# A change to a kernel

A Trainium2 kernel in raw Bass. Each change is traced through the code before it is run; then its result is given, and at the end why.

## The inputs

From the reference program:

~~~python
D_MODEL = 1024
BATCH = 1
SEQ = 512
DEPTH = 1
CHUNK = 64
EPS = 1e-6
A_HEADS = 8
A_HEAD_DIM = 64
A_WIDTH = A_HEADS * A_HEAD_DIM
A_LEFT_CHUNKS = 8
A_MAX_REL = 128
B_HEADS = 8
B_KEY_DIM = 64
B_VAL_DIM = 64
B_KWIDTH = B_HEADS * B_KEY_DIM
B_VWIDTH = B_HEADS * B_VAL_DIM
C_HEADS = 8
C_Q_RANK = 256
C_KV_RANK = 128
C_NOPE = 64
C_ROPE = 32
C_V = 64
C_WIDTH = C_HEADS * C_V
C_QBLOCK = 128
ROPE_BASE = 10000.0
N_BRANCH = 3
BRANCH_WIDTH = 512
D_FF = 4 * D_MODEL
IN_SPLIT_SIZES = (A_WIDTH, A_WIDTH, A_WIDTH,
                  B_KWIDTH, B_KWIDTH, B_VWIDTH, B_VWIDTH,
                  C_Q_RANK, C_KV_RANK, C_ROPE,
                  N_BRANCH * D_MODEL)
IN_COLS = sum(IN_SPLIT_SIZES)
DEPTH_2 = 2
Q_BLOCK = 128
N_MIXERS = 2
SB_HEADS = 16
SB_HEAD_DIM = D_MODEL // SB_HEADS
DIFF_HEADS = 8
DIFF_HEAD_DIM = D_MODEL // (2 * DIFF_HEADS)
DIFF_V_DIM = 2 * DIFF_HEAD_DIM
ROPE_THETA = 500000.0
ROT_DIM = DIFF_HEAD_DIM // 4
D_FF_2 = -(-8 * D_MODEL // (3 * 256)) * 256
def setup_inputs(seed=0):
    out = dict(first_inputs(seed))
    for name, value in second_inputs(seed + 1).items():
        if name != "x":
            out[name + "_2"] = value
    return out
def setup_inputs(seed=0):
    import zlib
    import numpy as np
    out = dict(_drawn_inputs(seed))
    spreads = {}
    factors = {'rel_bias': 3.809,
     'mla_q_norm_g': 8.0,
     'mla_kv_norm_g': 7.627,
     'attn_norm_2': 3.023,
     'q_norm_2': 8.0,
     'k_norm_2': 8.0,
     'lambda_q1_2': 4.648,
     'lambda_k1_2': 3.596,
     'lambda_q2_2': 3.644,
     'lambda_k2_2': 8.0,
     'sub_norm_2': 28.834,
     'ffn_norm_2': 3.21}
    for name, (base, spread) in spreads.items():
        noise = np.random.default_rng([zlib.crc32(name.encode()), seed]).standard_normal(out[name].shape)
        drawn = base * np.exp(spread * noise) if base else spread * noise
        out[name] = __import__('jax').numpy.asarray(drawn.astype(out[name].dtype))
    for name, factor in factors.items():
        out[name] = (out[name] * factor).astype(out[name].dtype)
    return out
~~~

## The kernel

This version passes the check below. Parts that the changes do not touch are left out, as marked.

~~~python
from contextlib import ExitStack
import numpy as np
import concourse.bass as bass
from concourse import mybir
ALU = mybir.AluOpType
ACT = mybir.ActivationFunctionType
F32 = mybir.dt.float32
F32R = mybir.dt.float32r
U32 = mybir.dt.uint32
I32 = mybir.dt.int32
AX = mybir.AxisListType.X
P = 128
# ... lines 13 to 121 left out
        self.chunks, self.banks = [], []
# ... lines 123 to 151 left out
    def banks(self):
        return ((4, 5), (6, 7))[self.v % 2]
# ... lines 154 to 171 left out
ATTN = {
# ... lines 173 to 194 left out
DIFF = (Diff(0), Diff(1))
# ... lines 196 to 205 left out
class Plan:
    def __init__(self):
        self.steps, self.chunks, self.later, self.brought, self.lows = [], [], [], set(), []
        self.banks, self.turn, self.ups = (0, 1, 2, 3), 0, []
# ... lines 210 to 228 left out
    def defer(self, n, *step):
        self.later.append([n, step])
        self.later.sort(key=lambda d: d[0])
# ... lines 232 to 241 left out
            self.turn += 1
    def lead(self, units, a, b):
        for u in units:
            self.place(u)
            for j in range(u.n):
                rest = self.due()
                if b == u.nk:
                    first = self.split(units[0].chunks[0] + 2)
                    rest = first + self.ready(u, j) + (self.low() if j else []) + rest
                else:
                    rest = self.low() + rest
                yield [("mm", u, 0, j * u.nk + a, j * u.nk + b)], rest
    def ready(self, u, j):
        steps = (self.split(u.chunks[0] + 2) if j == u.n - 1 else []) + [("ev", u, j)]
        if u.ev == "out" and u.arg["norm"] is not None:
            self.defer(1, "ev_low", u, j)
        if u.ev == "up" and u.arg["n"] == 2:
            self.defer(2 if u.arg["m"] < 4 else 1000, "merge", u.arg["m"] + j)
        if u.arg.get("ship"):
            self.defer(max(2, 10 - 2 * (u.arg["m"] + j)), "ship", u, j)
        if u.ev in ("bq", "bg", "gate"):
            self.defer(1, "sig2", u)
            self.defer(2, "sig3", u)
        if u.ev in ("bq", "bg"):
            self.defer(3, "ev2", u)
        return steps
    def gated(self, u):
        if u.ev == "fgate":
            self.defer(1, "ev3", u)
    def heads(self, u):
        self.defer(1, "dn_rope", u)
        for tt in range(4):
            self.defer((1, 1, 2, 3)[tt], "dn_sq", u, tt)
            self.defer((2, 2, 3, 4)[tt], "dn_sum", u, tt)
            self.defer((6, 6, 7, 7)[tt], "dn_mul", u, tt)
            self.defer(9 + tt, "dt", u, tt)
        self.defer(5, "dn_root", u)
    def dense(self, units, more=None, crossed=False, hold=0):
        n, order, held = 0, [], []
        for u in units:
            if u.kind == "win":
                pieces = [(k, 0, 0) for k in range(7)]
            elif u.kind == "rows":
                pieces = [(0, j * u.nk + k, j * u.nk + k + 2) for j in range(u.n) for k in range(0, u.nk, 2)]
            else:
                pieces = [(i, a, a + 2) for i in range(4) for a in range(0, 8, 2)]
            order += [(u, piece) for piece in pieces]
        if crossed:
            order = order[:3] + order[4:6] + order[3:4] + order[6:]
        for u, piece in order:
            tick, extra = self.low() + self.due(), (more or {}).get(n, [])
            n += 1
            if u.kind == "win":
                yield [("wp", u, piece[0])], self.seven(u, piece[0]) + tick + extra
                continue
            self.place(u)
            if u.kind == "rows" and piece[2] % u.nk == 0:
                steps = self.ready(u, piece[2] // u.nk - 1)
                if n <= hold:
                    held.append(steps.pop())
                    tick += steps + extra
                else:
                    self.gated(u)
                    tick += steps[:-1] + extra + steps[-1:]
            else:
                tick += extra
            if held and n > hold:
                tick.append(held.pop(0))
                self.gated(tick[-1][1])
            if u.halved(piece[1] // u.nk) and piece[2] % u.nk:
                tick += [("ev_half", u), ("ship_half", u)]
            if u.kind == "cols" and piece[2] == 8:
                if piece[0] == 3:
                    tick.append(("ev", u))
                    if u.ev == "dq":
                        self.heads(u)
                tick += self.split(u.chunks[piece[0]] + 2)
            yield [("mm", u, *piece)], tick
        rest = self.due(True)
        if rest:
# ... lines 322 to 333 stand in the diff
            first += [("wq", self.wins[u.v + 2]), ("ws", self.wins[u.v + 2])]
        if k == 6:
            self.defer(1, "wc", u, 4)
            if u.ev == "gate":
                self.defer(1, "wsig", u, 0)
                self.defer(2, "wsig", u, 1)
                self.defer(3, "wf", u, 0)
                self.defer(4, "wf", u, 1)
            else:
                for t in range(2):
                    self.defer(1 + t, "wf", u, t)
                    self.defer(1 + t, "wf_hi", u, t)
                    self.defer(2 + t, "wf_lo", u, t)
        return first
    def preparation(self, v, stage, wins, tick):
        more, w = {}, wins[0].v
        last_up = self.last_up[stage]
        def put(n, *step):
            more.setdefault(n, []).append(step)
        put(tick + 3, "wq", wins[0])
        for m in range(8):
            put(tick + 4 + m, "hn", v, stage, m)
        for k in range(4):
            put(tick + 12, "t_sum", stage, k)
            put(tick + 15 + 2 * k, "t_hi", stage, k)
            put(tick + 22 + k, "t_lo", stage, k)
        put(tick + 12, "ws", wins[0])
        for i in range(3):
            put(33 + i, "b_hi", stage, i, last_up)
            put(34 + i, "b_lo", stage, i)
        put(37, "wq", wins[1])
        put(37, "ws", wins[1])
        put(31, "wo_hi", 7 * w)
        put(32, "wo_lo", 7 * w)
        put(32, "wo_hi", 7 * w + 1)
        put(33, "wo_lo", 7 * w + 1)
        put(36, "wo_hi", 7 * w + 2)
        return more
    def run(self, ticks):
        for t in ticks:
            for part in t:
                self.steps.extend(part)
    def attn(self, a):
        for n in range(a.nt + a.o + 2):
            yield [("at", a, n)]
    def diff(self, d):
        for n in range(23):
            yield ([("df_soft", d, n - 1)] if d.g and 1 <= n < 17 else []) + [("df", d, n)]
            h = d.since(n, 1)
            if h is not None:
                yield [("df_norm", d, h)]
            if d.g == 0 and n < 16:
                yield [("df_soft", d, n)]
    def sb(self, g):
        for s in range(15):
            yield [("sb", g, s)]
    def hgrn(self):
        for _ in range(2):
            yield []
        for p in range(4):
            yield [("h_turn", p)]
        for tt in range(4):
            yield [("h_decay", tt)] + {2: [("h_sum", 0)], 3: [("h_part", 0, 1)]}.get(tt, [])
        exps = [(p, lv) for p in range(4) for lv in (1, 2, 3, 7, 4, 5, 6)]
        ends = []
        yield [("h_zero",), ("h_part", 0, 2), ("h_exp", *exps.pop(0))]
        yield [("h_weigh", 0, 1), ("h_part", 0, 3), ("h_exp", *exps.pop(0))]
        weigh = [(0, 2)]
        for p in range(4):
            for lv in range(8):
                tick = [("h_weigh", *w) for w in weigh]
                weigh = []
                part = {1: (p, 4), 2: (p, 5), 3: (p, 6), 4: (p + 1, 1), 5: (p + 1, 2), 7: (p + 1, 3)}.get(lv)
                if part is not None and part[0] < 4:
                    tick.append(("h_part", *part))
                if lv == 3 and p < 3:
                    tick.append(("h_sum", p + 1))
                if ends:
                    tick.append(ends.pop(0))
                if lv < 7:
# ... lines 414 to 430 left out
    def mla(self):
# ... lines 432 to 444 left out
        second, a = steps(1), ATTN["C0"]
        for i, tick in enumerate(self.attn(a)):
            yield tick + (second.pop(0) if i >= a.nt else [])
        yield from second
# ... lines 449 to 464 left out
    def make(self):
# ... lines 466 to 564 left out
        self.steps += [("first", 0), ("first", 1), ("open", 0, 0), ("open", 0, 1)]
        self.steps += [("first", m) for m in range(2, 7)] + [("open", 1, 0), ("first", 7), ("open", 1, 1)]
# ... lines 567 to 571 left out
        self.banks = (0, 1, 6, 7)
        self.run(self.dense(uA[8:]))
        self.banks = (2, 3)
# ... lines 575 to 578 left out
        self.banks = (0, 1)
        recurrence = list(self.hgrn())
        self.run(interleave(self.dense(uGA), iter(recurrence[:-4]), 44 / 48, False))
        self.banks = (0, 1, 4, 5)
        self.run(self.dense(uC, {2 + 2 * i: t for i, t in enumerate(recurrence[-4:])}))
        self.banks = (2, 3)
        self.run(interleave(self.dense(uGB), self.mla(), 85 / 48))
        self.banks = (0, 1, 2, 3)
# ... lines 587 to 595 left out
        self.banks = (0, 1, 6, 7)
        self.run(self.dense(uv[0]))
        self.add("sb_mask")
        self.banks = (2, 3)
        first, second = list(self.sb(0)), list(self.sb(1))
        self.run(spaced(self.dense(uq[1][:3] + uk[1][:3]), first[:13], SB_GAPS[0]))
        self.banks = (2, 3, 0, 5)
        self.run(self.dense(uv[1], {1: first[13], 4: first[14], 14: second[0]}))
        self.banks = (2, 3)
        self.run(spaced(self.dense(uq[1][3:] + uk[1][3:] + uoS[0]), second[1:], SB_GAPS[1]))
        self.banks = (0, 1, 2, 3)
# ... lines 607 to 609 left out
        for u, banks in zip(ud[0], ((0, 1, 2, 3), (4, 5, 0, 1), (2, 3, 0, 1))):
# ... lines 611 to 613 left out
        made, first, second = list(self.dense(ud[0] + ud[1], roots(4, True))), list(self.diff(DIFF[0])), list(self.diff(DIFF[1]))
        self.run(made[:44])
        self.run(interleave(iter(made[44:92]), iter(first), 43 / 48))
        self.run(interleave(iter(made[92:]), iter(second[:2]), 2 / 4))
        self.banks, self.turn = (2, 3), 0
        self.run(interleave(self.dense(uoD[0]), iter(second[2:21]), 19 / 16))
        self.banks, self.turn = (2, 3, 0, 1), 0
        ahead = uoD[1][:2]
        tail = [(steps, []) for steps in second[21:]]
# ... lines 623 to 628 left out
    def count(self):
# ... lines 630 to 632 left out
        for step in self.steps:
# ... lines 634 to 648 left out
            elif step[0] == "ev":
                u = step[1]
                for j in step[2:] or range(u.n):
# ... lines 652 to 656 left out
                    elif u.ev in ("bq", "bg", "gate"):
                        act += 1
                    elif u.ev == "bf":
                        pass
                    elif u.ev in ("vcopy", "c", "dq"):
                        act, dve = act + j % 2, dve + 1 - j % 2
                    elif u.ev == "fgate":
# ... lines 664 to 673 left out
            elif step[0] == "bf":
# ... lines 675 to 679 left out
            elif step[0] in ("ev2", "ev3"):
                dve += 1
                step[1].dve[0] = dve
            elif step[0] == "ev_half":
# ... lines 684 to 697 left out
SEMS = """pos gain con con2 x0 x1 x2 x3 bias xr0 xr1 xr2 xr3 cw out raw0 raw1
# ... lines 699 to 709 left out
    hn t_s t_hi t_lo b_hi b_lo wq0 wq1 w_s wo_hi wo_lo w_mm w_cp w_c w_sig w_f""".split()
class Once:
    def __init__(self, e, S):
        self.e, self.S, self.seen = e, S, {}
    def wait_ge(self, name, n):
        if n > self.seen.get(name, 0):
            self.seen[name] = n
            self.e.wait_ge(self.S[name], n)
# ... lines 718 to 742 left out
        self.ps = ctx.enter_context(nc.psum_tensor("ps", [P, 8 * T], F32))
        self.bank = [self.ps[:, i * T:(i + 1) * T] for i in range(8)]
# ... lines 745 to 912 left out
def later_half(ap, lv):
    return halves(ap, lv)[:, :, 1, :]
def before_middle(ap, lv):
    half = 64 >> lv
    return halves(ap, lv)[:, :, 0, half - 1:half].to_broadcast([P, T // (2 * half), half])
def tensor_program(pe, S, B, plan):
    at = Once(pe, S)
    emptied = {}
    ident = B.const("ident")
    def empty(bank):
        for name, n in emptied.get(bank, ()):
            at.wait_ge(name, n)
        return B.bank[bank]
    def transposes(bank, ins, rows=P):
        for i, a in enumerate(ins):
            last = pe.transpose(bank[0:rows, i * P:(i + 1) * P], a, ident)
        return last
    def begin():
        at.wait_ge("su_w", 1)
        zero = B.W[8]
        for _ in range(5):
            pe.matmul(B.bank[7][:, 0:384], zero[:, 0:P], zero[:, 0:384], start=True, stop=True)
    def mm_rows(u, a, b):
        j, hi, lo = a // u.nk, *B.chunk(u, 0)
        opened = u.chunks[0] < 2 and b <= 2
        at.wait_ge(*(("w_open", u.chunks[0] + 1) if opened else ("w_hi", u.chunks[0] + 1)))
        cs = slice(j * P, (j + 1) * P)
        if a % u.nk == 0:
            empty(u.banks[j])
        out = B.bank[u.banks[j]][:]
        ks = range(a % u.nk, a % u.nk + b - a)
        for k in ks:
            at.wait_ge(*src_ready(plan, u.src, k)[0])
            pe.matmul(out, hi[:, k, cs], B.tile(u.src, k)[0], start=k == 0, stop=False)
        at.wait_ge(*(("w_open_lo", u.chunks[0] + 1) if opened else ("w_lo", u.chunks[0] + 1)))
        for k in ks:
            pe.matmul(out, lo[:, k, cs], B.tile(u.src, k)[0], start=False, stop=False)
        for k in ks:
            at.wait_ge(*src_ready(plan, u.src, k)[1])
            last = pe.matmul(out, hi[:, k, cs], B.tile(u.src, k)[1], start=False, stop=k == u.nk - 1)
        if b % u.nk == 0:
            last.then_inc(S["mm"], 1)
            emptied[u.banks[j]] = plan.freed(u, j)
    def mm_cols(u, i, a, b):
        hi, lo = B.chunk(u, i)
        at.wait_ge("w_hi", u.chunks[i] + 1)
        at.wait_ge("w_lo", u.chunks[i] + 1)
        for n in range(a, b):
            kk, tt = n // 4, n % 4
            k = 2 * i + kk
            if k == 0:
                empty(u.banks[tt])
            out = B.bank[u.banks[tt]][:, 0:u.ncol]
            high, low = src_ready(plan, u.src, k)
            ts = slice(k * T + tt * P, k * T + tt * P + P)
            at.wait_ge(*high)
            pe.matmul(out, B.hh[:, ts], hi[:, kk, :], start=k == 0, stop=False)
            pe.matmul(out, B.hh[:, ts], lo[:, kk, :], start=False, stop=False)
            at.wait_ge(*low)
            last = pe.matmul(out, B.hl[:, ts], hi[:, kk, :], start=False, stop=k == 7)
            if k == 7:
                last.then_inc(S["mm"], 1)
                emptied[u.banks[tt]] = plan.freed(u, tt)
        if b == 8 and i < 3:
            last.then_inc(S["mm"], 1)
    def mm_half(u, a, b):
        j, half, hi, lo = a // u.nk, a % u.nk // 2, *B.chunk(u, 0)
        at.wait_ge("w_hi", u.chunks[0] + 1)
        at.wait_ge("w_lo", u.chunks[0] + 1)
        cs, ts = slice(j * P, (j + 1) * P), slice(256 * half, 256 * half + 256)
        empty(u.half_bank(j, half))
        out = B.bank[u.half_bank(j, half)][:, ts]
        for k in range(u.nk):
            high, low = src_ready(plan, u.src, k)
            at.wait_ge(*high)
            at.wait_ge(*low)
            pe.matmul(out, hi[:, k, cs], B.tile(u.src, k)[0][:, ts], start=k == 0, stop=False)
            pe.matmul(out, lo[:, k, cs], B.tile(u.src, k)[0][:, ts], start=False, stop=False)
            last = pe.matmul(out, hi[:, k, cs], B.tile(u.src, k)[1][:, ts], start=False, stop=k == u.nk - 1)
        last.then_inc(S["mm"], 1)
    def seven(u, k):
        i, (p, q), half = u.product(k), u.banks(), u.v % 2
        if k == 0:
            empty(p)
        elif k == 2:
            empty(q)
        elif k == 4:
            at.wait_ge("w_c", 4 * u.v + 1)
        elif k == 5:
            empty(3)
        elif k == 6:
            at.wait_ge("w_c", 4 * u.v + 2)
        first, second = slice(0, 256), slice(256, 512)
        out = {0: B.bank[p][:, second], 2: B.bank[q][:, first], 3: B.bank[q][:, second],
               5: B.bank[3][:, second if half else first]}.get(k, B.bank[p][:, first])
        (hi, lo), (high, low), name = B.operand(i), B.tokens(PRODUCTS[k][1]), PRODUCTS[k][1]
        ready = TOKEN_ORDER.index(name) + 1 + 3 * u.stage if name in TOKEN_ORDER else TOKEN_SUMS.index(name) + 1 + 4 * u.stage
        at.wait_ge("wo_hi", i + 1)
        at.wait_ge("b_hi" if name in TOKEN_ORDER else "t_hi", ready)
        for n in range(4):
            pe.matmul(out, hi[:, n, :], high[:, n, :], start=n == 0 and k not in (4, 6), stop=False, skip_group_check=True)
        at.wait_ge("b_lo" if name in TOKEN_ORDER else "t_lo", ready)
        for n in range(4):
            pe.matmul(out, hi[:, n, :], low[:, n, :], start=False, stop=False, skip_group_check=True)
        at.wait_ge("wo_lo", i + 1)
        for n in range(4):
            last = pe.matmul(out, lo[:, n, :], high[:, n, :], start=False, stop=n == 3, skip_group_check=True)
        last.then_inc(S["w_mm"], 1)
        if k == 5:
            emptied[3] = (("w_c", 4 * u.v + 3),)
        elif k == 6:
            emptied[p], emptied[q] = (("w_c", 4 * u.v + 4),), (("w_cp", 2 * u.v + 2),)
    def mm(u, i, a, b):
        if u.kind == "rows" and u.halved(a // u.nk):
            mm_half(u, a, b)
        elif u.kind == "rows":
            mm_rows(u, a, b)
        else:
            mm_cols(u, i, a, b)
    def stat(v):
        bank, ones = empty(7), B.const("onesD")
        at.wait_ge("con", 16)
        at.wait_ge("n_add", 7 * v + 7)
        pe.matmul(bank[:], ones, B.W[0][:], start=True, stop=True).then_inc(S["n_st"], 1)
        emptied[7] = (("n_r", 2 * v + 1),)
        if v == 2:
            bank = empty(6)
            at.wait_ge("fin_add", 7)
            pe.matmul(bank[:], ones, B.fin(0), start=True, stop=True).then_inc(S["fin_st"], 1)
            emptied[6] = (("fin_t", 1),)
    def column(v):
        bank = empty(6)
        at.wait_ge(*root_ready(H_OF_NORM[v]))
        for tt in range(4):
            last = pe.matmul(bank[:, tt:tt + 1], B.W[8][:, tt * P:(tt + 1) * P], ident[:, 0:1], start=True, stop=True)
        last.then_inc(S["n_ct"], 1)
        emptied[6] = (("n_c", COLUMN_OF[v] + 1),)
    def attn_scores(a, i):
        p, qt, hf = a.where(i)
        nk, qs = (qt + 1) * P, slice(qt * P, (qt + 1) * P)
        b = a.X[i % len(a.X)]
        bank = empty(b)
        if a.name == "A":
            for name, n in plan.freed(plan.uA[p], 0) + plan.freed(plan.uA[4 + p], 0):
                at.wait_ge(name, n)
            rr = slice(64 * hf, 64 * hf + 64)
            q, k = B.f4("F0")[rr, p, :], B.f4("F2")[rr, p, :]
        else:
            g, h = int(a.name[1]), 2 * p + hf
            at.wait_ge("c_kta" if h % 2 else "c_ktd", 4 * g + 3 + h // 2)
            q, k = (B.F[f][0:96, h * T:(h + 1) * T] for f in C_HEADS[g])
        pe.matmul(bank[:, 0:nk], q[:, qs], k[:, 0:nk], start=True, stop=True).then_inc(S["at_s"], 1)
        emptied[b] = (("at_b" if a.name == "A" else "at_e", a.i(i)),)
    def attn_turn(a, i):
        b = a.TB[i % len(a.TB)]
        bank = empty(b)
        w = B.W[a.P1[i % 4]]
        at.wait_ge("at_w", a.i(i))
        transposes(bank, [w[:, kt * P:(kt + 1) * P] for kt in range(a.where(i)[1] + 1)]).then_inc(S["at_t"], 1)
        emptied[b] = (("at_p", a.i(i)),)
    def attn_product(a, p):
        bank = empty(7)
        at.wait_ge("at_p", a.i(8 * p + 7))
        for kt in range(4):
            for hf in range(2):
                if a.name == "A":
                    v = B.f4("F3")[:, kt, p * P + 64 * hf:p * P + 64 * hf + 64]
                    at.wait_ge(*plan.freed(plan.uA[8], kt)[0])
                else:
                    g = int(a.name[1])
                    v = B.c_value()[:, kt, 4 * g + 2 * p + hf, :]
                    at.wait_ge("c_kd", 4 * g + 4)
                last = pe.matmul(bank[64 * hf:64 * hf + 64, kt * P:T], v, B.f4(a.to(8 * p + hf))[:, kt, kt * P:T],
                                 start=kt == 0, stop=kt == 3, skip_group_check=True)
        last.then_inc(S["at_o"], 1)
        emptied[7] = (("at_yh", a.pair(p)), ("at_yl", a.pair(p)))
    def attn(a, n):
        if n < a.nt:
            if a.name != "A":
                attn_scores(a, n)
            elif n % 2 == 0:
# ... lines 1094 to 1100 left out
    def diff_scores(d, i):
        h, qt = i // 4, i % 4
        nk, b = (qt + 1) * P, d.X(i)
        two = [empty(b), empty(b + 1)]
# ... lines 1105 to 1113 left out
    def diff_turn(d, i):
        bank = empty(6)
# ... lines 1116 to 1119 left out
    def diff_product(d, h):
        pt, uv = B.f4(d.PT[h]), plan.ud[d.g][2]
        bank = empty(7)
# ... lines 1123 to 1138 left out
    def diff_norm(d, h):
        bank = empty(d.ms(h))
# ... lines 1141 to 1143 left out
    def h_turn(p):
        bank = empty(6)
# ... lines 1146 to 1149 left out
    def h_decay(tt):
        b = 4 + tt % 2
        bank = empty(b)
# ... lines 1153 to 1156 left out
    def h_sum(p):
        bank = empty(6)
# ... lines 1159 to 1163 left out
    def h_state(p):
        two = [empty(b) for b in h_pair(p, 7)]
# ... lines 1166 to 1178 left out
    def h_score(p, lv):
        two = [empty(b) for b in h_pair(p, lv)]
# ... lines 1181 to 1197 left out
    def h_carry(p):
        two = [empty(b) for b in H_OUT]
# ... lines 1200 to 1229 left out
    def c_turn(j):
        bank = empty((6, 1)[j % 2])
# ... lines 1232 to 1236 left out
    def c_q(g, tt):
        b = C_BANKS[tt % 3]
        bank = empty(b)
# ... lines 1240 to 1247 left out
    def c_heads(g, h, n, name):
        b = (6, 1)[h % 2]
        bank = empty(b)
# ... lines 1251 to 1257 left out
    def c_kv(g, tt):
        b = C_BANKS[tt % 3]
        bank = empty(b)
# ... lines 1261 to 1268 left out
    def sb_turn(g, s):
        v, _, qts = sb_item(g, s)
        w = B.sb_beta(v)
        two = [empty(SB_T[g] + hf) for hf in range(2)]
# ... lines 1273 to 1278 left out
    def sb_product(g, s):
        v, p, qts = sb_item(g, s)
        b, turned, v4 = SB_O[p % 2], B.sb_turned(v), B.f4("F8" if g else "F3")
        if s % 3 == 0:
            empty(b)
# ... lines 1284 to 1295 left out
    def sb_scores(g, s):
        q, k = (B.f4(f) for f in (("F4", "F6") if g else ("F0", "F2")))
        v, p, qts = sb_item(g, s)
        two = [empty(SB_X[g] + hf) for hf in range(2)]
# ... lines 1300 to 1318 left out
    def dt(u, h):
        n = u.arg["at"]
        bank = empty(6)
# ... lines 1322 to 1332 left out
def scalar_program(act, S, B, plan, load_table, gains):
    at = Once(act, S)
# ... lines 1335 to 1347 left out
    def split(n):
# ... lines 1349 to 1352 left out
        act.copy(B.wh[s][:, 0:nk * ncol], B.raw[s][:, 0:nk * ncol]).then_inc(S["w_hi"], 1)
    def open_part(n, i):
        cs = open_columns(i)
        at.wait_ge(f"raw{n}", 16)
        act.copy(B.wh[n][:, cs], B.raw[n][:, cs]).then_inc(S["w_hi" if i else "w_open"], 1)
    def first(m):
# ... lines 1359 to 1384 left out
    def merge(m):
# ... lines 1386 to 1388 left out
        act.copy(B.tile(("merged", 1), m)[0], B.xt(m)).then_inc(S["h_hi"], 1)
    def ev(u, *js):
        if u.ev in ("bq", "bg", "gate", "fgate"):
            return sigmoid(u)
        for j in js or range(u.n):
# ... lines 1394 to 1396 left out
                at.wait_ge("n_c", COLUMN_OF[NORM_OF_H[u.src[1]]] + 1)
                at.wait_ge("mm", u.done[j])
                act.mul(B.F[to][:, j * T:(j + 1) * T], bank[:], B.column(u.src[1])[:, j:j + 1]).then_inc(S["ev_a"], 1)
            elif u.ev == "c" and j % 2:
                at.wait_ge("n_c", 1)
                at.wait_ge("mm", u.done[j])
                act.mul(B.F["F4"][:, j * 416:(j + 1) * 416], bank[:, 0:416], B.column(0)[:, j:j + 1]).then_inc(S["ev_a"], 1)
            elif u.ev == "relu2":
                n = u.arg["tile"]
                at.wait_ge("ev_d", u.dve[j])
                if n >= 4:
                    at.wait_ge("f_hi", n - 3)
                    at.wait_ge("f_lo", n - 3)
                act.activation(B.W[4 + n % 4][:], B.W[n % 4][:], ACT.Square).then_inc(S["ev_a"], 1)
                at.wait_ge("ev_a", u.act[j])
                high(u, 4 + n % 4)
            elif u.ev == "fup":
                at.wait_ge("ev_d", u.dve[0])
                high(u, u.arg["wk"])
            elif u.ev == "out" and u.arg["norm"] is not None:
                at.wait_ge("ev_d", u.dve[j])
                normed_high(u.arg["norm"], u.arg["m"] + j)
    def ev_low(u, j):
        squares(u.arg["norm"], u.arg["m"] + j)
    def high(u, w):
        js = slice(u.arg["j"] * T, (u.arg["j"] + 1) * T)
        act.copy(B.pair(("f", u.arg["f"]))[0][:, js], B.W[w][:]).then_inc(S["f_hi"], 1)
    def sigmoid(u):
        bank = B.bank[u.banks[0]]
        if u.ev == "gate":
            w = B.W[u.arg["at"] % 4]
            bank = w
        else:
            w = B.W[u.arg["wk"]]
            if "before" in u.arg:
                at.wait_ge("ev_d", u.arg["before"].dve[0])
                if u.ev == "fgate":
                    at.wait_ge("f_lo", u.arg["before"].arg["tile"] + 1)
        at.wait_ge("ev_s", u.scaled[0])
        act.activation(w[:], bank[:], ACT.Exp, scale=-1.0).then_inc(S["ev_a"], 1)
        if u.ev == "fgate":
            sig2(u)
            sig3(u)
    def sig_tile(u):
        return B.W[u.arg["at"] % 4 if u.ev == "gate" else u.arg["wk"]]
    def sig2(u):
        at.wait_ge("ev_a", u.act[0])
        act.activation(sig_tile(u)[:], sig_tile(u)[:], ACT.Ln, bias=one).then_inc(S["sig"], 1)
    def sig3(u):
        at.wait_ge("sig", u.sig - 1)
        act.activation(sig_tile(u)[:], sig_tile(u)[:], ACT.Exp, scale=-1.0).then_inc(S["sig"], 1)
    def weight_high(i):
        u, name = plan.wins[i // 7], PRODUCTS[i % 7][0]
        if i >= 4:
            at.wait_ge("w_mm", i - 3)
        if name[0] == "A":
            at.wait_ge(f"wq{u.v % 2}", 16 * (u.v // 2 + 1))
        else:
            at.wait_ge("w_s", 4 * u.v + WEIGHT_PART[name] - 3)
        if i == 7 * u.others[0].v + 2:
            at.wait_ge("mm", plan.last_up[u.stage].end())
        act.copy(B.operand(i)[0], B.weight_part(u.v, name).rearrange("p (k c) -> p k c", k=4)).then_inc(S["wo_hi"], 1)
    def token_high(stage, k):
        at.wait_ge("t_s", 4 * stage + k + 1)
        act.copy(B.token_sum(B.sums_high, k), B.token_sum(B.sums, k)).then_inc(S["t_hi"], 1)
    def part_high(stage, i, last_up):
        at.wait_ge("hn", 8 * stage + 8)
        at.wait_ge("mm", last_up.end())
        act.copy(B.token_part(B.hh[:], TOKEN_ORDER[i]), B.token_part(B.Q[1][:], TOKEN_ORDER[i])).then_inc(S["b_hi"], 1)
    def seven_sigmoid(u, t):
        to, n = B.W[u.tiles(1)[t]], 3 * (2 * plan.gates.index(u) + t)
        if u.group:
            at.wait_ge("w_f", 2 * (u.v - 2) + 2)
        else:
            at.wait_ge("f_hi", u.others[1].arg["tile"])
            at.wait_ge("f_lo", u.others[1].arg["tile"])
        at.wait_ge("w_c", 4 * u.v + 3 + t)
        act.activation(to[:], B.W[u.tiles()[t]][:], ACT.Exp, scale=-1.0).then_inc(S["w_sig"], 1)
        at.wait_ge("w_sig", n + 1)
        act.activation(to[:], to[:], ACT.Ln, bias=one).then_inc(S["w_sig"], 1)
        at.wait_ge("w_sig", n + 2)
        act.activation(to[:], to[:], ACT.Exp, scale=-1.0).then_inc(S["w_sig"], 1)
    def seven_copy(u, n):
        p, q = (B.bank[b] for b in u.banks())
        a, b = (B.W[i] for i in u.tiles(2 if u.ev == "up" else 0))
        if n == 1:
            if u.ev == "up" and u.group:
                at.wait_ge("w_f", 2 * (u.v - 2) + 2)
            else:
                tiles, back = [x.arg["tile"] for x in u.others if "tile" in x.arg], u.group - (4 if u.ev == "relu2" else 2)
                free = tiles[back] + 2 if back >= 0 else tiles[0]
                at.wait_ge("f_hi", free)
                at.wait_ge("f_lo", free)
            at.wait_ge("w_mm", 7 * u.v + 1)
            act.copy(a[:, 0:256], p[:, 256:512]).then_inc(S["w_cp"], 1)
        else:
            at.wait_ge("w_mm", 7 * u.v + 4)
            act.copy(b[:], q).then_inc(S["w_cp"], 1)
    def seven_high(u, t):
        j = u.arg["j"] + t
        at.wait_ge("w_f", 2 * u.v + t + 1)
        act.copy(B.pair(("f", u.arg["f"]))[0][:, j * T:(j + 1) * T],
                 B.W[u.tiles(2 if u.ev == "up" else 0)[t]][:]).then_inc(S["f_hi"], 1)
    def bf(u, i):
        k = B.f4("F1")
        if i < 2:
            for n in (2 * i, 2 * i + 1):
                at.wait_ge("bf_m", n + 1)
                act.activation(B.W[4 + n][:], B.W[4 + n][:], ACT.Exp, scale=-1.0).then_inc(S["bf_e"], 1)
                at.wait_ge("bf_e", 2 * n + 1)
                act.activation(B.W[4 + n][:], B.W[4 + n][:], ACT.Ln, bias=one).then_inc(S["bf_e"], 1)
        else:
            for n in (2 * i - 4, 2 * i - 3):
                at.wait_ge("ev_d", u.dve[n])
                act.activation(k[:, n, :], k[:, n, :], ACT.Exp, scale=-1.0).then_inc(S["bf_k"], 1)
    def attn(a, n):
        if a.name == "A" and 0 <= n - a.t < a.nt:
            turned(a, n - a.t)
        i = n - a.e
        if 0 <= i < a.nt:
            nk, w, st = (a.where(i)[1] + 1) * P, B.W[a.P1[i % 4]], B.stat(i)
            src = w if a.name == "A" else B.bank[a.X[i % len(a.X)]]
            if i >= 4:
                at.wait_ge("at_t", a.i(i - 4))
            at.wait_ge("at_m", a.i(i))
            act.activation(w[:, 0:nk], src[:, 0:nk], ACT.Exp, bias=st[:, 0:1],
                           accum_out=st[:, 1:2]).then_inc(S["at_e"], 1)
        if a.name != "A" and 0 <= n - a.t < a.nt:
            turned(a, n - a.t)
        p = a.ends(n - a.o - 1)
        if p is not None:
            y = a.pair(p) - 1
            ys = slice(y % 4 * T, (y % 4 + 1) * T)
            at.wait_ge("at_o", y + 1)
            act.copy(B.R[0][:, ys], B.bank[7][:]).then_inc(S["at_yh"], 1)
    def turned(a, i):
        p, qt, _ = a.where(i)
        at.wait_ge("at_o", a.pair(p) - len(a.PT))
        at.wait_ge("at_t", a.i(i))
        dst = B.f4(a.to(i))[:, 0:qt + 1, qt * P:(qt + 1) * P]
        src = B.bank[a.TB[i % len(a.TB)]][:, 0:(qt + 1) * P].rearrange("p (k t) -> p k t", k=qt + 1)
        act.copy(dst, src).then_inc(S["at_p"], 1)
    def diff(d, n):
        h = d.since(n, 3)
        if h is not None:
            at.wait_ge("df_y", d.h(h))
            act.copy(B.R[2 * d.g][:, h * T:(h + 1) * T], B.W[7 + h % 2][:]).then_inc(S["df_yh"], 1)
        if 3 <= n < 19:
            diff_copy(d, n - 3)
        if n >= 8 and n % 4 == 0:
            h = n // 4 - 2
            at.wait_ge("df_yl", d.h(h) - 2)
            at.wait_ge("df_o", d.h(h))
            act.activation(B.W[7 + h % 2][:], B.bank[7][:], ACT.Square).then_inc(S["df_sq"], 1)
    def diff_soft(d, i):
        nk, b, st = (i % 4 + 1) * P, d.X(i), B.two_stats(i)
        for j, slots in ((0, d.P1), (1, d.P2)):
            p = B.W[slots[i % len(slots)]]
            at.wait_ge("df_t" if j else "df_w", d.i(i - len(slots)) if i >= len(slots) else 16 * d.g)
            at.wait_ge("df_m", d.i(i))
            act.activation(p[:, 0:nk], B.bank[b + j][:, 0:nk], ACT.Exp, bias=st[:, j, 0:1],
                           accum_out=st[:, j, 1:2]).then_inc(S["df_e"], 1)
    def diff_copy(d, i):
        h, qt = i // 4, i % 4
        if d.g == 0:
            at.wait_ge("df_o", h)
        else:
            at.wait_ge("df_o", d.h(h) - 2 if h > 1 else 4)
            at.wait_ge("dt_t", 12)
        at.wait_ge("df_t", d.i(i))
        src = B.bank[6][:, 0:(qt + 1) * P].rearrange("p (k t) -> p k t", k=qt + 1)
        act.copy(B.f4(d.PT[h])[:, 0:qt + 1, qt * P:(qt + 1) * P], src).then_inc(S["df_p"], 1)
    def diff_norm(d, h):
        w = B.W[7 + h % 2]
        at.wait_ge("df_st", d.h(h))
        act.activation(w[:], B.bank[d.ms(h)][:], ACT.Ln, bias=eps, scale=1.0).then_inc(S["df_ln"], 1)
        at.wait_ge("df_ln", 2 * d.h(h) - 1)
        act.activation(w[:], w[:], ACT.Exp, scale=-0.5).then_inc(S["df_ln"], 1)
# ... lines 1575 to 1577 left out
    def h_sum(p):
# ... lines 1579 to 1584 left out
        act.copy(B.h_sums(p), B.bank[6][:]).then_inc(S["hg_cp"], 1)
# ... lines 1586 to 1603 left out
        act.activation(B.h_parts(), B.h_squares(), ACT.Ln, bias=eps, scale=1.0).then_inc(S["hg_r"], 1)
        at.wait_ge("hg_r", 2 * p + 1)
        act.activation(w, w, ACT.Exp, scale=-0.5).then_inc(S["hg_r"], 1)
    def h_low(p):
        at.wait_ge("hg_d", 2 * p + 2)
        to = B.R[2][:, p * T:(p + 1) * T].rearrange("p (t c j) -> p t c j", c=2, j=64)
        act.copy(to, B.h_tokens()).then_inc(S["yb_h"], 1)
# ... lines 1611 to 1629 left out
    def c_heads(g, h, n, name):
        if h % 2:
# ... lines 1632 to 1635 left out
            act.copy(B.F[name][0:96, h * T:(h + 1) * T], B.bank[(6, 1)[h % 2]][0:96, :]).then_inc(S["c_kta"], 1)
    def c_qt(g, h):
        c_heads(g, h, 0, C_HEADS[g][0])
    def c_kv(g, tt):
# ... lines 1640 to 1644 left out
        act.copy(B.c_heads("F2", tt)[:, :, 0:64], src[:, :, 0:64]).then_inc(S["c_ka"], 1)
    def c_kt(g, h):
        c_heads(g, h, 1, C_HEADS[g][1])
    def sb(g, s):
        if g == 0 and s == 0:
            load_table(SIGMOID)
        if 2 <= s < 14:
# ... lines 1652 to 1655 left out
            act.copy(B.sb_turned(v)[:, :, 0:n], B.two_banks(SB_T[g])[:, :, 0:n]).then_inc(S["sb_p"], 1)
        if 3 <= s and s % 3 == 2:
            v, p, _ = sb_item(g, s - 3)
            at.wait_ge("sb_o", v + 1)
            act.copy(B.R[2 * g][:, p * T:(p + 1) * T], B.bank[SB_O[p % 2]][:]).then_inc(S["sb_yh"], 1)
# ... lines 1661 to 1689 left out
    todo = {"begin": begin, "late": late, "split": split, "open": open_part, "first": first, "sq": sq, "root": root, "root2": root2, "merge": merge, "at": attn, "df": diff, "df_soft": diff_soft, "df_norm": diff_norm,
# ... lines 1691 to 1693 left out
            "wo_hi": weight_high, "t_hi": token_high, "b_hi": part_high, "wsig": seven_sigmoid, "wcp": seven_copy, "wf_hi": seven_high}
# ... lines 1695 to 1697 left out
def vector_program(dve, S, B, plan):
    at = Once(dve, S)
# ... lines 1700 to 1762 left out
    def first(m):
# ... lines 1764 to 1806 left out
    def ev(u, *js):
        if u.ev == "bf":
            return
        for j in js or range(u.n):
# ... lines 1811 to 1813 left out
            elif u.ev == "qcopy":
# ... lines 1815 to 1820 left out
            elif u.ev == "kcopy":
# ... lines 1822 to 1826 left out
            elif u.ev in ("vcopy", "dq") and j % 2 == 0:
# ... lines 1828 to 1832 left out
            elif u.ev == "c" and j % 2 == 0:
# ... lines 1834 to 1837 left out
            elif u.ev == "gate":
# ... lines 1839 to 1845 left out
            elif u.ev == "relu2":
# ... lines 1847 to 1854 left out
            elif u.ev == "fgate":
                scale(u, j, bank)
            elif u.ev == "fup":
# ... lines 1858 to 1863 left out
            elif u.ev == "up":
                ev_up(u, j, bank)
            elif u.ev == "out":
                ev_out(u, j, bank)
    def ev3(u):
        bank, w = B.bank[u.banks[0]], B.W[u.arg["wk"]]
# ... lines 1870 to 1897 left out
    def combine(u, n):
# ... lines 1899 to 1901 left out
        if n == 1:
            at.wait_ge("w_cp", 2 * v + 1)
            at.wait_ge("w_mm", 7 * v + 2)
            dve.tensor_tensor(a[:, 0:256], p[:, 0:256], a[:, 0:256], ALU.add).then_inc(S["w_c"], 1)
        elif n == 2:
            at.wait_ge("w_cp", 2 * v + 2)
            at.wait_ge("w_mm", 7 * v + 5)
            dve.tensor_tensor(a[:, 256:512], p[:, 0:256], b[:, 256:512], ALU.add).then_inc(S["w_c"], 1)
        elif n == 3:
# ... lines 1911 to 1917 left out
    def seven_value(u, t):
# ... lines 1919 to 1922 left out
        elif u.ev == "gate":
# ... lines 1924 to 1964 left out
        bank, w = B.bank[u.banks[0]], B.W[u.arg["wk"]]
# ... lines 1966 to 2127 left out
        ps = slice(p * T, (p + 1) * T)
# ... lines 2129 to 2185 left out
    todo = {"late": late, "late2": late2, "split_low": split_low, "open": open_part, "first": first, "add": add, "root": root, "root2": root2, "xfin": xfin, "column": column,
# ... lines 2187 to 2193 left out
def gpsimd_program(pool, S, B, plan):
    at = Once(pool, S)
# ... lines 2196 to 2226 left out
    def token_sums(stage, k):
        hn, out = B.normed(), B.token_sum(B.sums, k)
        first, second = slice(0, 256), slice(256, 512)
        at.wait_ge("hn", 8 * stage + 8)
        a, b = {0: (hn[:, 0:4, second], hn[:, 0:4, first]), 1: (hn[:, 4:8, second], B.token_sum(B.sums, 0)),
                2: (hn[:, 4:8, second], hn[:, 0:4, second]), 3: (hn[:, 4:8, first], B.token_sum(B.sums, 1))}[k]
# ... lines 2233 to 2368 left out
def sync_program(sp, S, B, plan, dram):
    at = Once(sp, S)
# ... lines 2371 to 2422 left out
    def seven(u):
        if u.v - u.others[0].v >= 2:
            at.wait_ge("wo_lo", 7 * (u.v - 1))
        elif u.v % 2:
# ... lines 2427 to 2439 left out
    S = {n: ctx.enter_context(nc.semaphore(n)) for n in SEMS}
    B = Memory(nc, ctx)
# ... lines 2442 to 2471 left out
        parts.append(np.stack([w[0, 0], w[0, 1], w[1, 1], w[1, 0]], axis=1).reshape(-1))
# ... lines 2473 to 2501 left out
~~~

## The check

Each version is built for the chip and then run in the instruction-level simulator with its race detector on. The run must end, and the outputs must be finite and agree with the reference within bounds. A version can fail by a data race, a semaphore race, a deadlock, NaN or inf, wrong values, a read of memory that it has not written, or a refusal by the build. The simulator fills memory that was never written with NaN and refuses most reads of bytes that still belong to an earlier tile.

## Change 1, to the kernel above

~~~diff
--- before.py
+++ after.py
@@ -322,12 +322,12 @@
             yield [], rest
     def seven(self, u, k):
         first, i = [], u.product(k)
-        if k in (1, 4):
-            self.defer(0, "wcp", u, {1: 1, 4: 2}[k])
         if k in (2, 5, 6):
             first.append(("wc", u, {2: 1, 5: 2, 6: 3}[k]))
         if i + 3 < 7 * (u.last + 1):
             first.append(("wo_hi", i + 3))
+        if k in (1, 4):
+            first.append(("wcp", u, {1: 1, 4: 2}[k]))
         if i + 2 < 7 * (u.last + 1):
             first.append(("wo_lo", i + 2))
         if k == 5 and u.v + 2 <= u.last:
~~~

### Trace

1. The diff has one hunk, in `Plan.seven`. The step `("wcp", u, 1 or 2)` used to go through `self.defer(0, ...)`. It is now appended to `first` directly, after `wo_hi` and before `wo_lo`. It touches banks p and q of the window, the W tiles that `seven_copy` writes, and semaphores `w_cp`, `w_mm`, `f_hi`, `f_lo` and `w_f`. No shape or index changes.

2. Where did the step sit before? `dense` evaluates `tick = self.low() + self.due()` first and calls `self.seven(u, piece[0])` afterwards. A defer made inside `seven` at k=1 therefore could come out only at a later `due()`, that is at k=2. The yield there is `self.seven(u, piece[0]) + tick + extra`, so the old Scalar order at k=2 was `wo_hi(i+3)`, then `wcp 1`. Now the Scalar order at k=1 is `wo_hi(i+3)`, then `wcp 1`. The copy comes one product earlier.

3. Semaphore values, with product index i = 7v+k (consistent with `plan.wins[i // 7]` and `PRODUCTS[i % 7]`). `weight_high(i)` waits `w_mm` >= i-3. Old order at k=2: `wo_hi(7v+5)` waits `w_mm` >= 7v+2, so products k=0 and k=1 have completed before `wcp 1` starts. It is always emitted, since 7v+5 < 7(last+1) even for v = last. New order at k=1: `wo_hi(7v+4)` waits `w_mm` >= 7v+1, and `seven_copy` itself also waits `at.wait_ge("w_mm", 7 * u.v + 1)`. Only product k=0 is covered.

4. What does product k=1 write? In `seven`, k=0 goes to `B.bank[p][:, second]`, while k=1 falls to the default `B.bank[p][:, first]`. Both are bank p. The copy is `act.copy(a[:, 0:256], p[:, 256:512])`, also bank p, on the same 128 partitions. The columns are disjoint, so no byte is shared. Does that suffice? The Trainium skill's PSUM page says any two of TensorE, ScalarE and VectorE on one bank and quadrant at once collide, even at disjoint columns, with wrong reads, and that guarding goes by bank and quadrant, not by address.

5. Does anything else order them? For v=0: `w_mm` reaches 1 when k=0 ends; Scalar is released, and TensorE goes on to k=1 after waiting only on `wo_hi` >= 2, its token waits and `wo_lo` >= 2. None of these depends on `w_cp`; k=1 calls neither `empty` nor a `w_c` wait (those stand at k=0, 2, 4, 5, 6). A middle trip, v=1: `wcp 1` waits `w_mm` >= 8 while k=1 raises it to 9, so the same gap remains. The last window has it too, as `wo_hi(7v+4)` still waits only 7v+1. The twelve matmuls of k=1 follow k=0 directly, so the copy lands beside them.

6. Is the Vector read of the same bank guarded? `combine(u, 1)` waits `w_cp` 2v+1 and `w_mm` 7v+2, and k=4, the next writer of p, waits `w_c` 4v+1. Those reads are ordered; the exposed pair is only ACT's copy against k=1.

7. The second copy, at k=4: it waits `w_mm` >= 7v+4, so k=2 and k=3, the writers of q, are done. k=4 and k=6 write p and k=5 writes bank 3. The next user of q waits through `emptied[q]` on `w_cp` 2v+2. This copy is clean in its new place.

8. Can the earlier position deadlock? At k=1 the copy waits for k=0, whose own operands were issued earlier. For an `up` window with a nonzero group, `w_f` 2(v-2)+2 belongs to window v-2, finished long before. The `f_hi`/`f_lo` targets come from `u.others`, whose construction is left out, as is `tiles`; the visible `back` offsets of 2 or 4 point to earlier groups. Later steps such as `wo_hi` for the next product are only delayed by k=0's completion. No cycle shows. The `w_cp` counts and their order are unchanged, so no wait changes its meaning.

9. Weighing: the deferral let a `wo_hi` wait on 7v+2 stand in front of the first copy, and the move removes that cover. From the first window on, ScalarE reads bank p while TensorE may write its other half, with nothing ordering them. The values would agree byte for byte in a model blind to banks, which is the main doubt. The forecast is a PSUM bank conflict reported as a data race.

Verdict before the run: it fails with a data race (chance of passing: 17 in 100).

### Result

The version failed with a data race.

~~~text
PsumBankConflict: PSUM bank conflict (core 0): Activation READ(ps) and the earlier PE WRITE(ps) both use PSUM bank 4, partitions 0-31, and nothing orders them: the earlier instruction is PE instruction #3203 and engine Activation is only synchronized with PE instructions through #3191.
Prior Instruction I-3963 :  PE Matmult out=[dt.float32@ps_set+2048:[[4096, 128], [1, 256]]] in=[dt.float32r@hh_set+1536:[[4096, 128], [1, 256]], dt.float32r@wx_set+1920:[[2048, 128], [1, 128]]] start_tensor_calc=False stop_tensor_calc=True tile_size=(128, 128) tile_position=(0, 0)  update:S[w_mm]++1
Current Instruction I-20265 : ACT TensorCopy wait:S[f_lo]>=8 out=[dt.float32@W0_set:[[512, 128], [1, 256]]] in=[dt.float32@ps_set+2304:[[4096, 128], [1, 256]]]  update:S[w_cp]++1
~~~

## Trying a fix

Steps 4 and 5 found it: PE #3203, at `ps_set+2048`, ends product k=1's twelve matmuls; the copy at `ps_set+2304` knows only #3191, product k=0. The moved copy needs a wait for count 7v+2, placed in `seven_copy` so that the new step order stays.

~~~diff
--- before.py
+++ after.py
@@ -1488,5 +1488,5 @@
                 at.wait_ge("f_hi", free)
                 at.wait_ge("f_lo", free)
-            at.wait_ge("w_mm", 7 * u.v + 1)
+            at.wait_ge("w_mm", 7 * u.v + 2)
             act.copy(a[:, 0:256], p[:, 256:512]).then_inc(S["w_cp"], 1)
         else:
~~~

Count 7v+2 is reached only when k=1 has finished, and the next writer of bank p, k=4, waits for `w_c` 4v+1, which follows the copy. Product k=1 precedes the copy in the plan and takes its operands from earlier steps, so no cycle shows. No count changes. The remaining risk is a W tile reused too early, since `tiles` and `others` are left out; the printed waits make that unlikely. Chance of passing: 90 in 100.

The patched version passed the check.

The run confirms that waiting for count 7v+2 orders the first copy after product k=1; the patched version was not run on a chip. It cures the fault. It gives up the overlap with k=1, hence the start "one product earlier", but keeps the new queue place. A `w_cp` 2v+1 wait before k=1 in TensorE's `seven` is another place, untried. The forecast's "no cycle shows" leaned on the left-out `due` and `product`.

## Why change 1 failed

The rule is on a skill page (PSUM), and it decides the case: accesses by two engines to one bank and quadrant must be ordered, even when the columns differ.

In the passing kernel `wo_hi` at k=2, waiting `w_mm` 7v+2, very likely stood before the copy on ScalarE; `due` is not printed.

On a chip, overlapping accesses would do harm: the PSUM page reports `PSUM_COLLISION` and wrong data from colliding reads (not run).

The trace in hindsight. The forecast was right. Steps 3 to 5 decided it, and they hold. Step 2 rested on the unprinted `due`, step 3 on the unprinted `product`, and step 8 left the `f_hi`/`f_lo` targets open. The result settles the doubt in step 9: the checker does track banks, not only bytes. It names one pair, in an even window since bank 4 is p; "From the first window on" is not shown by it. The patched version passed with the copy in its new queue place, so the run showed no second fault behind the first.

To carry over. When a PSUM evacuation is moved earlier in a matmul sequence, check that it is ordered, before or after, against every access by another engine to any column of that bank and quadrant, and look for waits that earlier instructions on the same engine had been supplying.
